# A change to a kernel

A Trainium2 kernel in raw Bass. Each change is traced through the code before it is run; then its result is given, and at the end why.

## The inputs

From the reference program:

~~~python
D_MODEL = 1024
BATCH = 1
SEQ = 256
DEPTH = 1
CHUNK = 64
EPS = 1e-6
D_MIX = D_MODEL
D_A = D_MIX // 2
A_HEADS = 4
A_HEAD_DIM = D_A // A_HEADS
GMLP_BLOCK = 128
D_B = D_MIX - D_A
B_HEADS = 4
B_KEY_DIM = D_B // B_HEADS
B_VAL_DIM = D_B // B_HEADS
D_BK = B_HEADS * B_KEY_DIM
D_BV = B_HEADS * B_VAL_DIM
D_IN = 2 * D_A + 2 * D_BK + 2 * D_BV
N_GROUPS = 4
EXPERTS_PER_GROUP = 8
N_EXPERTS = N_GROUPS * EXPERTS_PER_GROUP
TOP_K_IN_GROUP = 2
D_EXPERT = D_MODEL // 2
MOE_BLOCK = 256
GRID_W = 64
HEAD_DIM = 64
NA_HEADS = 8
NA_WIN_H = 8
NA_WIN_W = 16
GQA_HEADS = 8
GQA_KV_HEADS = 2
Q_BLOCK = 128
ROPE_THETA = 10000.0
PEER_HEADS = 8
PEER_NKEYS = 128
PEER_EXPERTS = PEER_NKEYS * PEER_NKEYS
PEER_QDIM = 256
PEER_HALF = PEER_QDIM // 2
PEER_TOPK = 16
PEER_CHUNK = 128
NA_WIDTH = NA_HEADS * HEAD_DIM
GQA_Q_WIDTH = GQA_HEADS * HEAD_DIM
GQA_KV_WIDTH = GQA_KV_HEADS * HEAD_DIM
IN_WIDTH = sum(IN_SPLITS)
IN_SPLIT_POINTS = tuple(int(p) for p in np.cumsum(IN_SPLITS)[:-1])
def setup_inputs(seed=0):
    out = dict(first_inputs(seed))
    for name, value in second_inputs(seed + 1).items():
        if name != "x":
            out[name + "_2"] = value
    return out
def setup_inputs(seed=0):
    import zlib
    import numpy as np
    out = dict(_drawn_inputs(seed))
    spreads = {}
    factors = {'hgrn_lower_bounds': 3.159,
     'b_group_router': 8.0,
     'b_expert_router': 2.845,
     'gqa_q_norm_g_2': 3.775,
     'gqa_k_norm_g_2': 3.196}
    for name, (base, spread) in spreads.items():
        noise = np.random.default_rng([zlib.crc32(name.encode()), seed]).standard_normal(out[name].shape)
        drawn = base * np.exp(spread * noise) if base else spread * noise
        out[name] = jnp.asarray(drawn.astype(out[name].dtype))
    for name, factor in factors.items():
        out[name] = (out[name] * factor).astype(out[name].dtype)
    return out
~~~

## The kernel

This version passes the check below. Parts that the changes do not touch are left out, as marked.

~~~python
from contextlib import ExitStack
import numpy as np
import concourse.bass as bass
from concourse import mybir
F32 = mybir.dt.float32
F32R = mybir.dt.float32r
U32 = mybir.dt.uint32
I32 = mybir.dt.int32
ALU = mybir.AluOpType
ACT = mybir.ActivationFunctionType
AX_X = mybir.AxisListType.X
P = 128
T = 256
NT = T // P
D = 1024
KD = D // P
EPS = 1e-6
# ... lines 18 to 22 left out
N_EXPERTS = 32
PER_GROUP = N_EXPERTS // N_GROUPS
D_EXPERT = 512
SLOTS = 2 * T
# ... lines 27 to 30 left out
DH = 64
GRID_W = 64
KROWS = T // GRID_W
WIN_W = 16
RPB_H, RPB_W = 15, 31
RPB_ROWS = 2 * KROWS - 1
GQA_HEADS = 8
KV_HEADS = 2
N_QK = GQA_HEADS + KV_HEADS
SCALE = DH ** -0.5
# ... lines 41 to 44 left out
RING = 6
CHUNK_COLS = 4096
IN1_ORDER = (3, 2, 5, 4, 1, 0)
CH_OUT1 = 6
CH_MOE = CH_OUT1 + 2
CH_IN2 = CH_MOE + 3 * N_EXPERTS
IN2_COLS = [(1536, 512), (2048, 256), (0, 512), (512, 512), (1024, 512),
            (2304, 512), (2816, 512), (3328, 512), (3840, 512)]
CH_PROJ = CH_IN2 + len(IN2_COLS)
# ... lines 54 to 61 stand in the diff
WIDTH = {CH_IN2 + i: cols for i, (_, cols) in enumerate(IN2_COLS)}
SPLIT_IN2 = 6
SPLIT_PROJ = SPLIT_IN2 + len(IN2_COLS)
# ... lines 65 to 74 left out
PAIR = [(0, 0), (0, 1), (0, 2), (1, 0), (1, 1), (1, 2)]
PAIRS = N_EXPERTS // 2
# ... lines 77 to 83 stand in the diff
    for name, n in parts:
        out[name] = (at, at + n)
# ... lines 86 to 89 left out
ROW_AT, ROW_N = columns(ROW_PARTS)
# ... lines 91 to 120 left out
def build(nc, dram, out):
    with ExitStack() as ctx:
        place = [16512]
        def keep(name, shape, dt=F32):
            n = 4
            for s in shape[1:]:
                n *= s
            t = nc.alloc_sbuf_tensor_at(name, shape, dt, offset=place[0])
            place[0] += (n + 31) // 32 * 32
            return t
        ARENA = 229344 - 176 * 1024
        ACTS = ARENA + RING * 16384
        def at(name, shape, offset, dt=F32):
            return nc.alloc_sbuf_tensor_at(name, shape, dt, offset=offset)
        def acts(name, shape, kib, dt=F32):
            return at(name, shape, ACTS + int(kib * 1024), dt)
        H_AT = place[0]
        h = keep("h", [P, NT, D])
        NT_AT = place[0]
        nT = keep("nT", [P, KD, T])
        param = keep("param", [P, PARAM_N])
        rows_qk = keep("rows_qk", [P, ROW_AT["b_s"][0]])
        stat_ss = keep("stat_ss", [P, NT])
        stat_ms = keep("stat_ms", [P, NT])
# ... lines 145 to 150 stand in the diff
        w_router = keep("w_router", [P, KD, N_GROUPS + N_EXPERTS])
        def c(name):
# ... lines 153 to 157 left out
        def prs(name):
            a, b = PARAM_AT[name]
            return param[:, a:b]
        def row(name):
            a, b = ROW_AT[name]
            first = ROW_AT["b_s"][0]
            return rows_qk[:, a:b] if b <= first else rows[:, a - first:b - first]
        ident = c("ident")
# ... lines 166 to 168 left out
        ring_rest = [at(f"ring_rest{s}", [P, CHUNK_COLS], ARENA + 16384 * s, F32R) for s in range(RING)]
        def ring_rest8(s):
            return ring_rest[s][:, :].rearrange("p (k f) -> p k f", k=8)
        def ring4(s):
            return ring[s][:, :].rearrange("p (k f) -> p k f", k=4)
        half_lead1 = [at(f"half_lead1{b}", [P, CHUNK_COLS // 2], ARENA + 16384 * IN1_SLOTS + 8192 * b, F32R) for b in range(2)]
        half_lead2 = [at(f"half_lead2{b}", [P, CHUNK_COLS // 2], ARENA + 16384 * LEAD_SLOT + 8192 * b, F32R) for b in range(2)]
# ... lines 176 to 182 stand in the diff
        hB = acts("hB", [P, HEADS, T], 16)
        hD1 = acts("hD1", [P, HEADS, T], 20)
# ... lines 185 to 224 left out
        gain_row = acts("gain_row", [P, D], 76)
# ... lines 226 to 254 left out
        QK = N_QK * DH
# ... lines 256 to 259 left out
        qk = acts("qk", [P, NT, QK], 20)
        vb = acts("vb", [P, NT, KV_HEADS * DH], 78)
        qk_sq = acts("qk_sq", [P, NT, QK], 26)
# ... lines 263 to 305 left out
        gates = at("gates", [P, PICKS], DEAD_AT + 1024)
        dots = at("dots", [P, PICKS], DEAD_AT + 2048)
# ... lines 308 to 315 stand in the diff
        assert place[0] <= ARENA
        two_banks = [ctx.enter_context(nc.psum_tensor(f"bank{2 * i}_{2 * i + 1}", [P, 1024], F32)) for i in range(4)]
        bank = [two_banks[i // 2][:, (i % 2) * 512:(i % 2 + 1) * 512] for i in range(8)]
        def sem(name):
            return ctx.enter_context(nc.semaphore(name))
# ... lines 321 to 325 left out
        h_ready = sem("h_ready")
        stat_sum = sem("stat_sum")
        stat_mean = sem("stat_mean")
        stat_root = sem("stat_root")
        xhat_ready = sem("xhat_ready")
        xhat_turned = sem("xhat_turned")
        nT_act = sem("nT_act")
        nT_dve = sem("nT_dve")
        half_hi = sem("half_hi")
        half_rest = sem("half_rest")
        half_hi_used = sem("half_hi_used")
# ... lines 337 to 369 left out
        gain_in = sem("gain_in")
# ... lines 371 to 394 left out
        y_act = sem("y_act")
# ... lines 396 to 401 left out
        combined = sem("combined")
# ... lines 403 to 407 left out
        p2_done = sem("p2_done")
        p2_act = sem("p2_act")
# ... lines 410 to 442 left out
        gain22_in = sem("gain22_in")
# ... lines 444 to 451 stand in the diff
        best_exp = sem("best_exp")
# ... lines 453 to 461 left out
            def link(ins):
                n[0] += 1
                ins.then_inc(s, 1)
                eng.wait_ge(s, n[0])
# ... lines 466 to 499 left out
        H_COUNT = [0, 4, 8, 10, 14, 18]
        H_COUNT_0 = [0, 4, 7, 9, 14, 17]
        OTHER_TABLES = (2, 4, 5)
        def act_stats(act, n):
            if n in OTHER_TABLES:
                act.wait_ge(stat_root, n)
                act.activation(stat_warm[:, :], stat_sd[:, :], ACT.Sqrt)
            if n == 0:
                act.wait_ge(x_in, 16)
            else:
                act.wait_ge(h_ready, H_COUNT_0[n])
            act.activation(xhat[:, 0, :], h[:, 0, :], ACT.Square, accum_out=stat_ss[:, 0:1]).then_inc(stat_sum, 1)
            act.wait_ge(stat_mean, n + 1)
            act.activation(stat_sd[:, :], stat_ms[:, :], ACT.Sqrt).then_inc(stat_root, 1)
        def dve_stats(dve, link, n):
            if n == 0:
                dve.wait_ge(x_in, 16)
            else:
                dve.wait_ge(h_ready, H_COUNT[n])
            dve.scalar_tensor_tensor(xhat[:, 1, :], h[:, 1, :], 1.0, h[:, 1, :], ALU.mult, ALU.mult,
                                     accum_out=stat_ss[:, 1:2]).then_inc(stat_sum, 1)
            dve.wait_ge(stat_sum, NT * (n + 1))
            dve.tensor_scalar(stat_ms[:, :], stat_ss[:, :], 1.0 / D, EPS, ALU.mult, ALU.add).then_inc(stat_mean, 1)
            dve.wait_ge(stat_root, n + 1)
            link(dve.reciprocal(stat_rs[:, :], stat_sd[:, :]))
        def dve_xhat(dve):
            for t in range(NT):
                dve.tensor_scalar(xhat[:, t, :], h[:, t, :], stat_rs[:, t:t + 1], None,
                                  ALU.mult).then_inc(xhat_ready, 1)
# ... lines 529 to 536 left out
        def act_nT(act, m, gain):
            for b in (0, 2):
                act.wait_ge(xhat_turned, 4 * m + b + 1)
                for k in (2 * b, 2 * b + 1):
                    last = act.activation(nT[:, k, :], bank[b][:, (k % 2) * T:(k % 2 + 1) * T], ACT.Copy,
                                          scale=pr(gain, k))
                last.then_inc(nT_act, 1)
        def dve_nT(dve, m, gain):
            for b in (1, 3):
                dve.wait_ge(xhat_turned, 4 * m + b + 1)
                for k in (2 * b, 2 * b + 1):
                    last = dve.tensor_scalar(nT[:, k, :], bank[b][:, (k % 2) * T:(k % 2 + 1) * T], pr(gain, k),
# ... lines 549 to 555 stand in the diff
                SCORED[a, t] = len(SCORED) + 1
        def token_span(tiles):
            return slice(tiles[0] * P, (tiles[-1] + 1) * P)
# ... lines 559 to 565 stand in the diff
                for k in (2 * b, 2 * b + 1):
                    last = act.activation(nT_hi[:, k, :], bank[b][:, (k % 2) * T:(k % 2 + 1) * T], ACT.Copy,
                                          scale=pr(gain, k))
                last.then_inc(nT_act, 1)
        def dve_nT_rest(dve, m, gain, nT_hi):
            for b in range(4):
                dve.wait_ge(nT_act, SPLIT_TURN[m] + b + 1)
                for k in (2 * b, 2 * b + 1):
                    last = dve.scalar_tensor_tensor(nT_lo[:, k, :], bank[b][:, (k % 2) * T:(k % 2 + 1) * T], pr(gain, k),
                                                    nT_hi[:, k, :].bitcast(F32), ALU.mult, ALU.subtract)
                last.then_inc(nT_dve, 1)
        def wait_nT_split(pe, m):
            pe.wait_ge(nT_act, SPLIT_TURN[m] + 4)
            pe.wait_ge(nT_dve, SPLIT_TURN[m] + 4)
        def half_view(tile, chunk, part):
            width = WIDTH.get(chunk, 512)
            return tile[:, 4 * part * width:4 * (part + 1) * width].rearrange("p (k f) -> p k f", k=4)
        def half_in(tiles, i, half):
            chunk, part = HALVES[i][half]
            return half_view(tiles[slot_of(chunk)], chunk, part)
        def half_lead(i, half):
            return half_view((half_lead1 if i < SPLIT_IN2 else half_lead2)[half], HALVES[i][half][0], 0)
        def act_half(act, i, half):
            n = 2 * i + half
            ring_wait(act, HALVES[i][half][0])
            if n >= 2:
                act.wait_ge(half_hi_used, n - 1)
                act.wait_ge(half_rest, n - 1)
            act.activation(half_lead(i, half), half_in(ring, i, half), ACT.Copy).then_inc(half_hi, 1)
        def pool_half(pool, i, half):
            pool.wait_ge(half_hi, 2 * i + half + 1)
            pool.tensor_tensor(half_in(ring_rest, i, half), half_in(ring, i, half),
                               half_lead(i, half).bitcast(F32), ALU.subtract).then_inc(half_rest, 1)
        def dve_half(dve, i, half):
# ... lines 600 to 609 stand in the diff
                    return pe.matmul(dst, w[:, k, part], x[:, 4 * half + k, :], start=start, stop=stop)
                return pe.matmul(dst, x[:, 4 * half + k, part], w[:, k, :], start=start, stop=stop)
# ... lines 612 to 618 stand in the diff
                begins = ends
            last.then_inc(half_hi_used, 1)
            pe.wait_ge(half_rest, 2 * i + half + 1)
            for dst, by_channel, tile, ends in outs:
                for k in range(4):
                    last = product(dst, by_channel, tile, rest_in, x_hi, k, False, half == 1 and k == 3 and ends)
                if half == 1 and ends:
                    last.then_inc(done, 1)
# ... lines 627 to 631 left out
        def pe_rows(pe, dst, s, t, width=512):
# ... lines 633 to 652 left out
        def _(sp):
            def load(n, src, cols=CHUNK_COLS):
                if n >= IN1_SLOTS:
                    sp.wait_ge(*chunk_read(former(n)))
                sp.dma_start(ring[slot_of(n)][:, 0:cols], src).then_inc(ring_full[slot_of(n)], 16)
# ... lines 658 to 664 left out
            first = ROW_AT["b_s"][0]
# ... lines 666 to 677 left out
            for i in range(RPB_ROWS):
                first = (RPB_H // 2 - (KROWS - 1) + i) * RPB_W + RPB_W // 2
# ... lines 680 to 698 left out
            with sp.Fori(2, PAIRS) as pair:
                reload(0, pair)
                reload(1, pair)
                reload(5, pair - 1)
                reload(3, pair)
# ... lines 704 to 718 stand in the diff
                load(CH_OUT2 + i, dram["w_out_2"][i])
            for i in range(3):
                load(CH_WQ + i, dram["w_q"][i])
            sp.wait_ge(merged_ready, 4)
            sp.dma_start(keysT[:, :, :], dram["keysT"].rearrange("c (a n) -> c a n", n=NKEYS)).then_inc(keys_in, 16)
            sp.dma_start(gain22_row[:, :], dram["gain22_row"].broadcast_to([P, D])).then_inc(gain22_in, 16)
            load(CH_WQ + 3, dram["w_q"][3])
            sp.wait_ge(query_done, 2 * len(QUERIES))
            sp.dma_start(gain_f[:, :], dram["norm_f_g"].broadcast_to([P, D])).then_inc(final_in, 16)
# ... lines 728 to 732 left out
        def _(pool):
# ... lines 734 to 755 left out
            with pool.If(load_most > BLOCK):
                def many_copies(e, peeled):
                    first = pool.value_load(starts_i[0:1, bass.ds(e, 1)], min_val=0, max_val=SLOTS)
                    for b in range(BLOCKS_MAX):
                        if b or not peeled:
                            pool.wait_ge(many_up, e * BLOCKS_MAX + b)
                        pool.tensor_copy(x_blk[0][:, :, :], xs[:, :, bass.ds(first + b * BLOCK, BLOCK)]).then_inc(x_ready, 1)
# ... lines 763 to 765 left out
            with pool.Else():
                def expert_input(e, j, peeled):
                    first = pool.value_load(starts_i[0:1, bass.ds(e, 1)], min_val=0, max_val=SLOTS)
                    if not peeled:
                        pool.wait_ge(w_used, 2 * e - 2)
                    pool.tensor_copy(x_blk[j][:, :, :], xs[:, :, bass.ds(first, BLOCK)]).then_inc(x_ready, 1)
                for j in range(2):
                    expert_input(j, j, True)
                with pool.Fori(1, PAIRS) as pair:
                    for j in range(2):
                        expert_input(2 * pair + j, j, False)
            for i in range(PICKS):
                unit, b = i // TOPK, i % ROWS_HELD
                if i % TOPK == 0:
# ... lines 780 to 786 stand in the diff
        @block.scalar
        def _(act):
            link = chain(act, act_step)
            act_stats(act, 0)
            act.wait_ge(const_in, 32)
            act_nT_lead(act, 0, "gain1", nT_hi1)
            act.wait_ge(half_hi, 1)
            act_half(act, 0, 1)
            act.wait_ge(lb_diff, 1)
            act.activation(lb[:, :], lbd[:, :], ACT.Sigmoid).then_inc(lb_sig, 1)
            for use, dst in enumerate((hF, hF, hQ, hQ, hG, hG)):
# ... lines 798 to 800 left out
                act.wait_ge(proj_done, use + 1)
                half = use % 2
                act.activation(dst[:, 2 * half:2 * half + 2, :].rearrange("p a t -> p (a t)"),
                               bank[IN1_BANK[use]][:, :], ACT.Sigmoid).then_inc(proj_act, 1)
# ... lines 805 to 841 left out
            for t in range(NT):
                act.activation(gex[:, t, :], lg[:, t, 0:N_GROUPS], ACT.Exp, bias=gneg[:, t:t + 1],
                               accum_out=gsum[:, t:t + 1]).then_inc(gsum_ready, 1)
# ... lines 845 to 848 left out
            for k in range(0, KD, 2):
                act.wait_ge(gather_done, k + 1)
                act.activation(xs[:, k, 0:SLOTS], bank[GATHER_BANK[k]][:, :], ACT.Copy,
                               scale=pr("gain2", k)).then_inc(xs_act, 1)
# ... lines 853 to 858 left out
            with act.If(load_most > BLOCK):
                def many_scalar(e, peeled):
                    first = act.value_load(starts_i[0:1, bass.ds(e, 1)], min_val=0, max_val=SLOTS)
                    for b in range(BLOCKS_MAX):
# ... lines 863 to 871 left out
                        act.activation(y_many[:, 0:512], bank[6][0:BLOCK, :], ACT.Copy).then_inc(y_act, 1)
                        act.wait_ge(y_act, n + 1)
                        act.wait_ge(y_dve, n + 1)
                        act.dma_start(y_sorted[bass.ds(first + b * BLOCK, BLOCK)], y_many[:, :]).then_inc(many_stored, 16)
                for half in range(2):
                    act.wait_ge(many_turned, half + 1)
                    act.activation(slot_wt[:, 2 * half:2 * half + 2, :].rearrange("p s t -> p (s t)"),
                                   bank[4 + half][:, :], ACT.Copy).then_inc(many_weighted, 1)
# ... lines 880 to 882 left out
                act.wait_ge(many_stored, 16 * N_EXPERTS * BLOCKS_MAX)
# ... lines 884 to 886 left out
            with act.Else():
                def silu(e, j):
                    act.wait_ge(w_used, 2 * e + 2)
                    act.activation(hid[j][BLOCK:P, :], bank[j][0:BLOCK, :], ACT.Silu).then_inc(sil_ready, 1)
                def turned(e, j):
# ... lines 892 to 903 stand in the diff
                        copy_out(0, 0)
                    turned(e, e)
                with act.Fori(1, PAIRS) as pair:
                    for j in range(2):
                        e = 2 * pair + j
# ... lines 909 to 932 stand in the diff
            for half in range(2):
                act_half(act, SPLIT_IN2 + 3, half)
            act_half(act, SPLIT_IN2 + 4, 0)
            for i in range(2):
                act.wait_ge(p2_done, 6 + i)
                act.activation(kaT[:, 2 * i:2 * i + 2, :].rearrange("p a t -> p (a t)"), bank[1 + i][:, :],
                               ACT.Copy).then_inc(p2_act, 1)
            for i in range(2):
                act.wait_ge(qk_turned, i + 1)
                act.activation(qbT[:, 2 * i:2 * i + 2, :].rearrange("p a t -> p (a t)"), bank[5 + i][:, :],
                               ACT.Copy).then_inc(qbT_ready, 1)
            act_half(act, SPLIT_IN2 + 4, 1)
            act_half(act, SPLIT_IN2 + 5, 0)
            for i in range(NA_HEADS):
                act.wait_ge(ta_ready, i + 1)
                for t in range(NT):
                    act.activation(prob_a[:, t, :], prob_a[:, t, :], ACT.Exp, bias=top_a[:, t:t + 1],
                                   accum_out=sum_a[:, t:t + 1]).then_inc(ea_ready, 1)
# ... lines 951 to 953 left out
                for t in range(NT):
                    act.activation(prob_b[:, t, :], bank[1][:, t * T:(t + 1) * T], ACT.Exp, bias=top_b[:, t:t + 1],
                                   scale=SCALE, accum_out=sum_b[:, t:t + 1]).then_inc(eb_ready, 1)
# ... lines 957 to 960 left out
                if i % 2:
                    dst = sga if i < 4 else sgb
                    for b in range(2):
                        use = i - 1 + b
# ... lines 965 to 974 left out
                act.activation(y_hi[1][other, i // 2, :], bank[4][other, 0:T], ACT.Copy).then_inc(y_high, 1)
# ... lines 976 to 980 left out
            def high_merged(i):
                act.wait_ge(merged_ready, i + 1)
                act.activation(sg_hi[:, 2 * i:2 * i + 2, :], sga[:, 2 * i:2 * i + 2, :], ACT.Copy).then_inc(merged_hi, 1)
# ... lines 984 to 986 left out
            act_half(act, SPLIT_OUT2, 0)
            high_merged(1)
            act_half(act, SPLIT_OUT2, 1)
            high_merged(2)
            act_half(act, SPLIT_OUT2 + 1, 0)
            high_merged(3)
            act_half(act, SPLIT_OUT2 + 1, 1)
# ... lines 994 to 1000 stand in the diff
                last.then_inc(nT_act, 1)
            turned_rows(0)
            act.wait_ge(h_ready, H_COUNT[4])
            act.activation(xhat[:, 0, :], h[:, 0, :], ACT.Square, accum_out=stat_ss[:, 0:1]).then_inc(stat_sum, 1)
            turned_rows(1)
            act.wait_ge(stat_mean, 5)
            act.activation(stat_sd[:, :], stat_ms[:, :], ACT.Sqrt).then_inc(stat_root, 1)
            def query_out(j):
# ... lines 1009 to 1011 left out
                for e in range(2):
                    act.wait_ge(query_done, 2 * j + e + 1)
                    act.activation(qT[j % 2][:, e, tok], bank[QUERY_BANK[e]][:, tok],
                                   ACT.Copy).then_inc(q_ready, 1)
            def score_out(j):
                a, tiles = QUERIES[j]
                act.wait_ge(score_done, j + 1)
                for t in tiles:
                    act.activation(sc[:, a, t, :, :].rearrange("p e n -> p (e n)"),
                                   bank[SCORE_BANK[j % 2]][:, 2 * t * NKEYS:2 * (t + 1) * NKEYS],
                                   ACT.Copy, scale=stat_rs[:, t:t + 1]).then_inc(score_ready, 1)
            def gate_powers(unit):
                act.wait_ge(best_ready, unit + 1)
                part = slice(unit * TOPK, (unit + 1) * TOPK)
                act.activation(gates[:, part], best[:, part], ACT.Exp, bias=best_neg[:, unit:unit + 1],
                               accum_out=best_sum[:, unit:unit + 1]).then_inc(best_exp, 1)
            def pick_diag(i):
# ... lines 1029 to 1032 left out
                link(act.activation(hidden[:, one], gelus[:, one], ACT.Copy, scale=gates[:, one]))
                if i >= DIAGS:
                    act.wait_ge(row_used, i - DIAGS + 1)
                act.activation(diags[i % DIAGS][:, :], ident, ACT.Copy, scale=hidden[:, one]).then_inc(diag_ready, 1)
            def final_square(t):
                act.wait_ge(h_ready, H_COUNT[4] + 2 * t + 1)
                act.activation(squares[:, 0:512], h[:, t, 0:512], ACT.Square, accum_out=stat_ss[:, t:t + 1]).then_inc(stat_sum, 1)
            def final_root(t):
# ... lines 1041 to 1047 stand in the diff
                score_out(j)
            for unit in range(ROUTED_AHEAD):
# ... lines 1050 to 1065 left out
        def _(pe):
# ... lines 1067 to 1069 left out
            def whole(i, outs, done):
                for half in range(2):
                    pe_half(pe, i, half, outs, done)
            for n, part in enumerate(IN1_ORDER):
# ... lines 1074 to 1078 left out
                if part in (4, 1):
                    outs = [(bank[banks[t]][:, :], False, t, True) for t in range(NT)]
                else:
                    outs = [(bank[banks[m // 2]][:, (m % 2) * T:(m % 2 + 1) * T], True, m, m % 2 == 1) for m in range(4)]
# ... lines 1083 to 1254 left out
            with pe.Else():
# ... lines 1256 to 1271 left out
                def down(e, pair, j, first):
                    pe.wait_ge(ring_full[W_SLOT[3 * j + 2]], pair_fill(pair, 3 * j + 2))
                    pe.wait_ge(hT_ready, e + 1)
                    if not first:
                        pe.wait_ge(y_act, e)
                    expert_out_both(bank[3], W_SLOT[3 * j + 2], hT[j]).then_inc(down_done, 2)
                def combine(pair, first, last):
# ... lines 1279 to 1284 stand in the diff
                        if last:
                            ins.then_inc(combined, 1)
                    if not last:
                        ins.then_inc(combined, 1)
# ... lines 1289 to 1291 left out
                gate_and_up(1, 0, 1, True)
                down(0, 0, 0, True)
# ... lines 1294 to 1317 stand in the diff
            pe.wait_ge(p2_act, 3)
            for i in range(2):
                for a in (2 * i, 2 * i + 1):
                    for t in range(NT):
                        o = (a % 2) * T + t * P
                        last = pe.transpose(bank[5 + i][:, o:o + P], qk[:, t, a * P:(a + 1) * P], ident)
# ... lines 1324 to 1343 left out
            def both_scores(i):
                for t in range(NT):
                    first = score(bank[0], qaT, kaT, i // 2, i, t)
# ... lines 1347 to 1494 left out
        def _(dve):
            link = chain(dve, dve_step)
            dve_stats(dve, link, 0)
            dve_xhat(dve)
            ring_wait(dve, HALVES[0][0][0])
# ... lines 1500 to 1505 stand in the diff
            dve.wait_ge(proj_act, 2)
            for hd in range(HEADS):
                last = dve.tensor_scalar(hF[:, hd, :], hF[:, hd, :], omlb[:, hd:hd + 1], lb[:, hd:hd + 1],
                                         ALU.mult, ALU.add)
            link(last)
            dve.tensor_scalar(hK[:, :, :], hF[:, :, :], -1.0, 1.0, ALU.mult, ALU.add).then_inc(f_ready, 1)
            for use, dst in ((2, hQ), (3, hQ), (4, hG), (5, hG)):
                dve.wait_ge(proj_act, use + 1)
                half = use % 2
                view = dst[:, 2 * half:2 * half + 2, :].rearrange("p a t -> p (a t)")
                dve.tensor_tensor(view, bank[IN1_BANK[use]][:, :], view, ALU.mult).then_inc(proj_dve, 1)
# ... lines 1517 to 1660 left out
                dve.tensor_scalar(xs[:, k, 0:SLOTS], bank[GATHER_BANK[k]][:, :], pr("gain2", k), None,
                                  ALU.mult).then_inc(xs_dve, 1)
# ... lines 1663 to 1686 left out
            with dve.Else():
# ... lines 1688 to 1691 left out
                def share_of(pair, first):
# ... lines 1693 to 1698 left out
                    dve.tensor_tensor(share[:, 0, :], share[:, 0, :], share[:, 1, :], ALU.add).then_inc(share_ready, 1)
# ... lines 1700 to 1712 left out
            dve.wait_ge(w_used, 2 * N_EXPERTS)
            for i, gain in enumerate(("qgain", "kgain")):
                for t in range(NT):
                    cs = c("cos")[:, t * DH:(t + 1) * DH]
                    sn = c("sin")[:, t * DH:(t + 1) * DH]
                    dve.tensor_tensor(cos_gain[:, i, t, :], cs, row(gain), ALU.mult)
# ... lines 1719 to 1745 stand in the diff
            rest_half(3)
            window_bias(1)
            rest_half(4)
            dve.wait_ge(p2_act, 3)
            link(dve.tensor_reduce(qk_ss[:, :], qk_sq[:, :, :].rearrange("p t (a d) -> p (t a) d", d=DH), AX_X, ALU.add))
            dve.tensor_scalar(qk_ss[:, :], qk_ss[:, :], 1.0 / DH, EPS, ALU.mult, ALU.add).then_inc(qk_ms, 1)
            dve.wait_ge(qk_sd, 1)
            link(dve.reciprocal(qk_rs[:, :], qk_rs[:, :]))
            heads = qk[:, :, :].rearrange("p t (a d) -> p (t a) d", d=DH)
            link(dve.tensor_tensor(heads, heads, spread(qk_rs[:, :].unsqueeze(2), [P, NT * N_QK, DH]), ALU.mult))
            rest_half(5)
# ... lines 1757 to 1836 left out
            def low_merged(i):
                part = slice(2 * i, 2 * i + 2)
                dve.wait_ge(merged_hi, i + 1)
                dve.tensor_tensor(sg_lo[:, part, :], sga[:, part, :], sg_hi[:, part, :].bitcast(F32), ALU.subtract).then_inc(merged_lo, 1)
# ... lines 1841 to 1850 left out
            rest_half(16 + NA_HEADS)
            rest_half(17 + NA_HEADS)
            def add_out2(half):
                for t in range(NT):
                    dve.wait_ge(out2_done, 2 * half + t + 1)
# ... lines 1856 to 1862 stand in the diff
                last.then_inc(nT_dve, 1)
            add_out2(0)
            turned_rows(0)
            add_out2(1)
            dve.wait_ge(h_ready, H_COUNT[4])
            dve.scalar_tensor_tensor(xhat[:, 1, :], h[:, 1, :], 1.0, h[:, 1, :], ALU.mult, ALU.mult,
                                     accum_out=stat_ss[:, 1:2]).then_inc(stat_sum, 1)
            turned_rows(1)
# ... lines 1871 to 1878 stand in the diff
                    dve.scalar_tensor_tensor(two_banks[X_BANKS[t]][:, part], h[:, t, part], stat_rs[:, t:t + 1], gain22_row[:, part],
                                             ALU.mult, ALU.mult).then_inc(x_row_ready, 1)
# ... lines 1881 to 1969 left out
def layouts(inputs):
# ... lines 1971 to 1974 left out
    def by_chunk(w):
        return by_partition(w.reshape(D, -1, 512).transpose(1, 0, 2))
    def by_half(w):
        return np.concatenate([by_partition(w[:, :, c:c + 512])[0] for c in (0, 512)], axis=1)
    def across(a):
        return a.reshape(-1, P).T
    out = {
        "x": g["x"][0],
        "const": constants(),
# ... lines 1984 to 1990 stand in the diff
        "w_sT": g["gmlp_w_s"][0].transpose(2, 0, 1).reshape(P, HEADS * P),
# ... lines 1992 to 2010 left out
def kernel(**inputs):
# ... lines 2012 to 2015 left out
    dram = {k: nc.dram_tensor(f"in_{k}", v.shape, mybir.dt.from_np(v.dtype), kind="ExternalInput").ap()
# ... lines 2017 to 2021 left out
~~~

## The check

Each version is built for the chip and then run in the instruction-level simulator with its race detector on. The run must end, and the outputs must be finite and agree with the reference within bounds. A version can fail by a data race, a semaphore race, a deadlock, NaN or inf, wrong values, a read of memory that it has not written, or a refusal by the build. The simulator fills memory that was never written with NaN and refuses most reads of bytes that still belong to an earlier tile.

## Change 1, to the kernel above

~~~diff
--- before.py
+++ after.py
@@ -54,8 +54,8 @@
 CH_OUT2 = CH_PROJ + 2
 CH_WQ = CH_OUT2 + 2
 CH_END = CH_WQ + 4
-LEAD_SLOT = 1
-BLOCK2_SLOTS = (2, 3, 4, 5, 0)
+LEAD_SLOT = 3
+BLOCK2_SLOTS = (2, 5, 0, 4, 1)
 IN1_SLOTS = 4
 HALVES = ([((n, 0), (n, 1)) for n in range(6)] + [((CH_IN2 + i, 0), (CH_IN2 + i, 1)) for i in range(len(IN2_COLS))]
           + [((CH_PROJ, c), (CH_PROJ + 1, c)) for c in range(2)] + [((CH_OUT2, k), (CH_OUT2 + 1, k)) for k in range(2)])
@@ -77,7 +77,7 @@
 CONST_PARTS = [("ident", P), ("iota", SLOTS), ("window", GRID_W), ("cos", NT * DH), ("sin", NT * DH),
                ("causal", P), ("scanmask", T), ("before", P), ("ones", P), ("group", N_EXPERTS), ("first_key", N_EXPERTS), ("pair_key", N_EXPERTS // 2)]
 PARAM_PARTS = [("gain1", KD), ("vgain", HEADS), ("lb0", HEADS), ("lb1", HEADS), ("ogain", HEADS),
-               ("gain2", KD), ("gain12", KD), ("gain22", KD)]
+               ("gain2", KD), ("gain12", KD), ("gain22", KD), ("gainf", KD)]
 ROW_PARTS = [("qgain", DH), ("kgain", DH), ("b_s", HEADS * P), ("b_router", N_GROUPS + N_EXPERTS)]
 def columns(parts):
     at, out = 0, {}
@@ -145,6 +145,10 @@
         stat_sd = keep("stat_sd", [P, NT])
         stat_warm = keep("stat_warm", [P, NT])
         stat_rs = keep("stat_rs", [P, NT])
+        stat_ss2 = keep("stat_ss2", [P, NT])
+        stat_rs1 = keep("stat_rs1", [P, NT])
+        raw_scale = keep("raw_scale", [P, NT])
+        gain_both = keep("gain_both", [P, KD])
         const = keep("const", [P, CONST_N])
         DEAD_AT = place[0] - 4 * (CONST_N - CONST_AT["causal"][0])
         rows = keep("rows", [P, ROW_N - ROW_AT["b_s"][0]])
@@ -176,7 +180,10 @@
         nT_hi1 = at("nT_hi1", [P, KD, T], ARENA + 16384 * (IN1_SLOTS + 1), F32R)
         nT_hi = at("nT_hi", [P, KD, T], DEAD_AT, F32R)
         nT_lo = at("nT_lo", [P, KD, T], NT_AT, F32R)
+        raw_hi = acts("raw_hi", [P, KD, T], 44, F32R)
+        raw_lo = acts("raw_lo", [P, KD, T], 8, F32R)
         xhat = acts("xhat", [P, NT, D], 0)
+        squares4 = acts("squares4", [P, 2 * NT, D], 20)
         mixT = acts("mixT", [P, 8, T], 0)
         hF = acts("hF", [P, HEADS, T], 8)
         hK = acts("hK", [P, HEADS, T], 12)
@@ -308,8 +315,10 @@
         gelus = at("gelus", [P, PICKS], DEAD_AT + 3072)
         hidden = at("hidden", [P, PICKS], DEAD_AT + 4096)
         diags = [at(f"diags{b}", [P, P], DEAD_AT + 5120 + 512 * b) for b in range(DIAGS)]
-        ROWS_AT = ([ACTS + 8192 * b for b in range(5)] + [ARENA + 16384 * 4 + 8192 * b for b in range(2)]
-                   + [ARENA + 16384 * LEAD_SLOT + 8192 * b for b in range(2)] + [ARENA + 16384 * 5 + 8192 * b for b in range(2)])
+        OUT2_LAST = BLOCK2_SLOTS[(CH_OUT2 + 1 - CH_IN2) % len(BLOCK2_SLOTS)]
+        WQ_FIRST = BLOCK2_SLOTS[(CH_WQ - CH_IN2) % len(BLOCK2_SLOTS)]
+        ROWS_AT = ([ACTS + 8192 * b for b in range(5)] + [ARENA + 16384 * OUT2_LAST + 8192 * b for b in range(2)]
+                   + [ARENA + 16384 * LEAD_SLOT + 8192 * b for b in range(2)] + [ARENA + 16384 * WQ_FIRST + 8192 * b for b in range(2)])
         held = [at(f"held{b}", [P, 2 * D], ROWS_AT[b]) for b in range(ROWS_HELD)]
         gain_f = at("gain_f", [P, D], NT_AT)
         assert DEAD_AT + 4 * KD * T <= qk_ss_at
@@ -444,8 +453,9 @@
         q_ready = sem("q_ready")
         score_done = sem("score_done")
         score_ready = sem("score_ready")
+        gained = sem("gained")
         row_turned = sem("row_turned")
-        row_scale = sem("row_scale")
+        scale_ready = sem("scale_ready")
         x_row_ready = sem("x_row_ready")
         row_of_ready = sem("row_of_ready")
         best_ready = sem("best_ready")
@@ -549,7 +559,7 @@
                                              None, ALU.mult)
                 last.then_inc(nT_dve, 1)
         WHOLE_TURN = {1: 6}
-        ROWS_TURN = 10
+        ROWS_TURN = 12
         SCORED = {}
         for a, tiles in QUERIES:
             for t in tiles:
@@ -559,7 +569,8 @@
         def wait_nT(eng, m):
             eng.wait_ge(nT_act, WHOLE_TURN[m])
             eng.wait_ge(nT_dve, WHOLE_TURN[m])
-        SPLIT_TURN = {0: 0, 2: 6}
+        SPLIT_TURN = {0: 0, 2: 8}
+        RAW_TURN = 6
         def act_nT_lead(act, m, gain, nT_hi):
             for b in range(4):
                 act.wait_ge(xhat_turned, 4 * m + b + 1)
@@ -600,10 +611,11 @@
             dve.wait_ge(half_hi, 2 * i + half + 1)
             dve.tensor_tensor(half_in(ring_rest, i, half), half_in(ring, i, half),
                               half_lead(i, half).bitcast(F32), ALU.subtract).then_inc(half_rest, 1)
-        def pe_half(pe, i, half, outs, done):
+        def pe_half(pe, i, half, outs, done, raw=False):
             rest_in = half_in(ring_rest, i, half)
             lead_in = half_lead(i, half)
-            x_hi = nT_hi1 if i < SPLIT_IN2 else nT_hi
+            x_hi = raw_hi if raw else nT_hi1 if i < SPLIT_IN2 else nT_hi
+            x_lo = raw_lo if raw else nT_lo
             def product(dst, by_channel, tile, w, x, k, start, stop):
                 part = slice(tile * P, (tile + 1) * P)
                 if by_channel:
@@ -612,7 +624,7 @@
             pe.wait_ge(half_hi, 2 * i + half + 1)
             begins = True
             for dst, by_channel, tile, ends in outs:
-                for x in (x_hi, nT_lo):
+                for x in (x_hi, x_lo):
                     for k in range(4):
                         start = begins and half == 0 and x is x_hi and k == 0
                         last = product(dst, by_channel, tile, lead_in, x, k, start, False)
@@ -704,15 +716,20 @@
                 reload(4, pair)
                 reload(2, pair)
             reload(5, PAIRS - 1)
+            def load_in2(i):
+                first, width = IN2_COLS[i]
+                load(CH_IN2 + i, dram["w_in_2"][:, KD * first:KD * (first + width)], KD * width)
+            load_in2(0)
             sp.wait_ge(w_used, 2 * N_EXPERTS)
             sp.wait_ge(rpb_spread, 16 * RPB_ROWS)
+            load_in2(1)
             for r in range(KROWS):
                 t, lo = r // 2, (r % 2) * GRID_W
                 first = KROWS - 1 - r
                 sp.dma_start(rel_bias[lo:lo + GRID_W, t, :, :],
                              rpb_wide[:, :, first:first + KROWS, :].rearrange("c a k d -> c a (k d)")).then_inc(bias_in, 16)
-            for i, (first, width) in enumerate(IN2_COLS):
-                load(CH_IN2 + i, dram["w_in_2"][:, KD * first:KD * (first + width)], KD * width)
+            for i in range(2, len(IN2_COLS)):
+                load_in2(i)
             for i, name in enumerate(("w_proj_a", "w_proj_b")):
                 load(CH_PROJ + i, dram[name])
             for i in range(2):
@@ -780,7 +797,7 @@
                     pool.wait_ge(row_of_ready, unit + 1)
                 if i >= ROWS_HELD:
                     pool.wait_ge(row_used, i - ROWS_HELD + 1)
-                elif ROWS_AT[b] >= ARENA + 16384 * 5 and ROWS_AT[b] < ACTS:
+                elif b >= 9:
                     pool.wait_ge(*chunk_read(CH_WQ))
                 pool.indirect_dma_start(held[b][:, :], None, dram["uv"],
                                         bass.IndirectOffsetOnAxis(ap=row_of[:, i:i + 1], axis=0)).then_inc(row_full[b], 16)
@@ -892,12 +909,13 @@
                     act.wait_ge(hid_turned, e + 1)
                     act.activation(hT[j][:, :, :].rearrange("p f s -> p (f s)"), bank[2][:, 0:4 * BLOCK],
                                    ACT.Copy).then_inc(hT_ready, 1)
-                def copy_out(e, j):
+                def copy_out(e, j, each=False):
                     act.wait_ge(down_done, 2 * e + 2)
                     for half in range(2):
                         last = act.activation(y_pair[j * BLOCK:(j + 1) * BLOCK, half * 512:(half + 1) * 512],
                                               bank[3][half * BLOCK:(half + 1) * BLOCK, :], ACT.Copy)
-                    last.then_inc(y_act, 1)
+                        if half or each:
+                            last.then_inc(y_act, 1)
                 for e in range(2):
                     silu(e, e)
                     if e:
@@ -909,24 +927,45 @@
                         silu(e, j)
                         copy_out(e - 1, 1 - j)
                         turned(e, j)
-                copy_out(N_EXPERTS - 1, 1)
-            act_stats(act, 2)
-            act_stats(act, 3)
+                copy_out(N_EXPERTS - 1, 1, True)
             act_half(act, SPLIT_IN2 + 0, 0)
             act_half(act, SPLIT_IN2 + 0, 1)
+            act.wait_ge(stat_root, 2)
+            act.activation(stat_warm[:, :], stat_sd[:, :], ACT.Sqrt)
+            def raw_lead(part):
+                act.wait_ge(row_turned, part + 1)
+                for k in range(4 * part, 4 * part + 4):
+                    last = act.activation(raw_hi[:, k, :], bank[k // 2][:, (k % 2) * T:(k % 2 + 1) * T], ACT.Copy,
+                                          scale=gain_both[:, k:k + 1])
+                last.then_inc(nT_act, 1)
+            raw_lead(0)
+            act.wait_ge(h_ready, H_COUNT[2])
+            for t in range(NT):
+                act.activation(squares4[:, t, :], h[:, t, :], ACT.Square, accum_out=stat_ss[:, t:t + 1]).then_inc(stat_sum, 1)
+                if t == 0:
+                    raw_lead(1)
+            for t in range(NT):
+                act.wait_ge(gained, t + 1)
+                act.activation(squares4[:, NT + t, :], xhat[:, t, :], ACT.Square, accum_out=stat_ss2[:, t:t + 1]).then_inc(stat_sum, 1)
+            act_half(act, SPLIT_IN2 + 1, 0)
+            for n in range(2):
+                act.wait_ge(stat_mean, 3 + n)
+                act.activation(stat_sd[:, :], stat_ms[:, :], ACT.Sqrt).then_inc(stat_root, 1)
+            act_half(act, SPLIT_IN2 + 1, 1)
             act_nT_lead(act, 2, "gain12", nT_hi)
-            for half in range(2):
-                act_half(act, SPLIT_IN2 + 1, half)
+            act.wait_ge(scale_ready, 1)
             for t in range(NT):
                 act.wait_ge(p2_done, t + 1)
-                act.activation(qk_sq[:, t, 0:512], bank[4 + t][:, :], ACT.Square)
-                act.activation(qk[:, t, 0:512], bank[4 + t][:, :], ACT.Copy).then_inc(p2_act, 1)
+                act.activation(qk_sq[:, t, 0:512], bank[4 + t][:, :], ACT.Square, scale=raw_scale[:, t:t + 1])
+                act.activation(qk[:, t, 0:512], bank[4 + t][:, :], ACT.Copy, scale=raw_scale[:, t:t + 1]).then_inc(p2_act, 1)
             act_half(act, SPLIT_IN2 + 2, 0)
             act.wait_ge(p2_done, 3)
             kv = bank[6][:, :].rearrange("p (t f) -> p t f", t=NT)
-            act.activation(qk_sq[:, :, 512:], kv[:, :, 0:KV_HEADS * DH], ACT.Square)
-            act.activation(qk[:, :, 512:], kv[:, :, 0:KV_HEADS * DH], ACT.Copy)
-            act.activation(vb[:, :, :], kv[:, :, KV_HEADS * DH:], ACT.Copy).then_inc(p2_act, 1)
+            for t in range(NT):
+                act.activation(qk_sq[:, t, 512:], kv[:, t, 0:KV_HEADS * DH], ACT.Square, scale=raw_scale[:, t:t + 1])
+                act.activation(qk[:, t, 512:], kv[:, t, 0:KV_HEADS * DH], ACT.Copy, scale=raw_scale[:, t:t + 1])
+                last = act.activation(vb[:, t, :], kv[:, t, KV_HEADS * DH:], ACT.Copy, scale=raw_scale[:, t:t + 1])
+            last.then_inc(p2_act, 1)
             act_half(act, SPLIT_IN2 + 2, 1)
             act.wait_ge(qk_ms, 1)
             act.activation(qk_rs[:, :], qk_ss[:, :], ACT.Sqrt).then_inc(qk_sd, 1)
@@ -994,7 +1033,7 @@
             act.wait_ge(stat_root, 4)
             act.activation(stat_warm[:, :], stat_sd[:, :], ACT.Sqrt)
             def turned_rows(part):
-                act.wait_ge(row_turned, part + 1)
+                act.wait_ge(row_turned, part + 3)
                 for k in (4 * part, 4 * part + 1):
                     last = act.activation(nT[:, k, :], bank[ROW_BANK[k // 2]][:, (k % 2) * T:(k % 2 + 1) * T], ACT.Copy,
                                           scale=pr("gain22", k))
@@ -1041,7 +1080,7 @@
                 act.wait_ge(stat_mean, 5 + t + 1)
                 act.activation(stat_sd[:, t:t + 1], stat_ms[:, t:t + 1], ACT.Sqrt).then_inc(stat_root, 1)
             query_out(0)
-            act.wait_ge(row_scale, 1)
+            act.wait_ge(scale_ready, 2)
             score_out(0)
             for j in range(1, QUERIED_AHEAD):
                 query_out(j)
@@ -1279,6 +1318,8 @@
                     pe.wait_ge(share_ready, 2 * pair + 2)
                     pe.wait_ge(y_act, 2 * pair + 2)
                     for use in range(4):
+                        if last and use == 2:
+                            pe.wait_ge(y_act, N_EXPERTS + 1)
                         half, t = divmod(use, NT)
                         ins = pe.matmul(bank[4 + use][:, :], share[:, 0, t * P:(t + 1) * P], y_pair[:, half * 512:(half + 1) * 512],
                                         start=first, stop=last)
@@ -1294,24 +1335,54 @@
                 turn(1, 1, False)
                 for j in range(2):
                     gate_and_up(2 + j, 1, j, False)
-                    if j:
-                        combine(0, True, False)
                     down(1 + j, j, 1 - j, False)
                     turn(2 + j, j, False)
+                    if j == 0:
+                        combine(0, True, False)
                 with pe.Fori(2, PAIRS) as pair:
                     for j in range(2):
                         e = 2 * pair + j
                         gate_and_up(e, pair, j, False)
-                        if j:
-                            combine(pair - 1, False, False)
                         down(e - 1, pair - 1 + j, 1 - j, False)
                         turn(e, j, False)
+                        if j == 0:
+                            combine(pair - 1, False, False)
                 down(N_EXPERTS - 1, PAIRS - 1, 1, False)
                 combine(PAIRS - 1, False, True)
+            def turn_raw(part):
+                for t in range(NT):
+                    pe.wait_ge(h_ready, H_COUNT[1] + 2 * part + t + 1)
+                    for k in range(4 * part, 4 * part + 4):
+                        o = (k % 2) * T + t * P
+                        last = pe.transpose(bank[k // 2][:, o:o + P], h[:, t, k * P:(k + 1) * P], ident)
+                last.then_inc(row_turned, 1)
+            turn_raw(0)
+            outs = [(bank[4 + t][:, :], False, t, True) for t in range(NT)]
+            w = half_lead(SPLIT_IN2, 0)
+            pe.wait_ge(half_hi, 2 * SPLIT_IN2 + 1)
+            pe.wait_ge(nT_act, RAW_TURN + 1)
+            for t in range(NT):
+                for k in range(4):
+                    pe.matmul(bank[4 + t][:, :], raw_hi[:, k, t * P:(t + 1) * P], w[:, k, :], start=(k == 0), stop=False)
+            turn_raw(1)
+            pe.wait_ge(nT_dve, RAW_TURN + 1)
+            for t in range(NT):
+                for k in range(4):
+                    last = pe.matmul(bank[4 + t][:, :], raw_lo[:, k, t * P:(t + 1) * P], w[:, k, :], start=False, stop=False)
+            last.then_inc(half_hi_used, 1)
+            w = half_in(ring_rest, SPLIT_IN2, 0)
+            pe.wait_ge(half_rest, 2 * SPLIT_IN2 + 1)
+            for t in range(NT):
+                for k in range(4):
+                    pe.matmul(bank[4 + t][:, :], raw_hi[:, k, t * P:(t + 1) * P], w[:, k, :], start=False, stop=False)
+            pe.wait_ge(nT_act, RAW_TURN + 2)
+            pe.wait_ge(nT_dve, RAW_TURN + 2)
+            pe_half(pe, SPLIT_IN2, 1, outs, p2_done, raw=True)
+            outs = [(bank[6][:, t * 256:(t + 1) * 256], False, t, t == NT - 1) for t in range(NT)]
+            pe_half(pe, SPLIT_IN2 + 1, 0, outs, p2_done, raw=True)
             pe_turn(pe, 2)
+            pe_half(pe, SPLIT_IN2 + 1, 1, outs, p2_done, raw=True)
             wait_nT_split(pe, 2)
-            whole(SPLIT_IN2 + 0, [(bank[4 + t][:, :], False, t, True) for t in range(NT)], p2_done)
-            whole(SPLIT_IN2 + 1, [(bank[6][:, t * 256:(t + 1) * 256], False, t, t == NT - 1) for t in range(NT)], p2_done)
             for i, banks in ((2, (7, 0)), (3, (1, 2))):
                 whole(SPLIT_IN2 + i, [(bank[banks[m // 2]][:, (m % 2) * T:(m % 2 + 1) * T], True, m, m % 2 == 1) for m in range(4)], p2_done)
             pe.wait_ge(qk_roped, 1)
@@ -1500,6 +1571,7 @@
             dve.tensor_copy(half_lead(0, 0), half_in(ring, 0, 0)).then_inc(half_hi, 1)
             dve.wait_ge(const_in, 32)
             dve.tensor_tensor(lbd[:, :], prs("lb0"), prs("lb1"), ALU.subtract).then_inc(lb_diff, 1)
+            dve.tensor_tensor(gain_both[:, :], prs("gain12"), prs("gainf"), ALU.mult)
             dve_nT_rest(dve, 0, "gain1", nT_hi1)
             dve.wait_ge(lb_sig, 1)
             link(dve.tensor_scalar(omlb[:, :], lb[:, :], -1.0, 1.0, ALU.mult, ALU.add))
@@ -1719,27 +1791,53 @@
                     for half in range(2):
                         last = dve.tensor_tensor(halves(sin_gain[:, i, t, :], half), halves(sn, half),
                                                  halves(row(gain), 1 - half), ALU.mult)
-            for use in range(4):
-                half, t = divmod(use, NT)
-                dve.wait_ge(combined, PAIRS + use)
-                dst = h[:, t, half * 512:(half + 1) * 512]
-                dve.tensor_tensor(dst, bank[4 + use][:, :], dst, ALU.add).then_inc(h_ready, 1)
-            dve_stats(dve, link, 2)
+            def rest_half(n):
+                dve_half(dve, SPLIT_IN2 + n // 2, n % 2)
+            def add_moe(half):
+                for t in range(NT):
+                    dve.wait_ge(combined, PAIRS + 2 * half + t)
+                    dst = h[:, t, half * 512:(half + 1) * 512]
+                    dve.tensor_tensor(dst, bank[4 + 2 * half + t][:, :], dst, ALU.add).then_inc(h_ready, 1)
+            def with_gain(t):
+                dve.tensor_tensor(xhat[:, t, :], h[:, t, :], gain_row[:, :], ALU.mult).then_inc(gained, 1)
+            def raw_rest(part):
+                dve.wait_ge(nT_act, RAW_TURN + part + 1)
+                for k in range(4 * part, 4 * part + 4):
+                    last = dve.scalar_tensor_tensor(raw_lo[:, k, :], bank[k // 2][:, (k % 2) * T:(k % 2 + 1) * T], gain_both[:, k:k + 1],
+                                                    raw_hi[:, k, :].bitcast(F32), ALU.mult, ALU.subtract)
+                last.then_inc(nT_dve, 1)
             dve.wait_ge(gain_in, 16)
-            for t in range(NT):
-                dve.scalar_tensor_tensor(h[:, t, :], h[:, t, :], stat_rs[:, t:t + 1], gain_row[:, :],
-                                         ALU.mult, ALU.mult).then_inc(h_ready, 1)
-            dve_stats(dve, link, 3)
+            add_moe(0)
+            dve.wait_ge(half_rest, 2 * SPLIT_IN2)
+            rest_half(0)
+            add_moe(1)
+            dve.wait_ge(h_ready, H_COUNT[2])
+            with_gain(0)
+            raw_rest(0)
+            with_gain(1)
+            raw_rest(1)
+            rest_half(1)
+            dve.wait_ge(stat_sum, 3 * NT)
+            dve.tensor_scalar(stat_ms[:, :], stat_ss[:, :], 1.0 / D, EPS, ALU.mult, ALU.add).then_inc(stat_mean, 1)
+            dve.wait_ge(stat_root, 3)
+            link(dve.reciprocal(stat_rs1[:, :], stat_sd[:, :]))
+            dve.wait_ge(stat_sum, 4 * NT)
+            link(dve.tensor_tensor(stat_ss2[:, :], stat_ss2[:, :], stat_rs1[:, :], ALU.mult))
+            link(dve.tensor_tensor(stat_ss2[:, :], stat_ss2[:, :], stat_rs1[:, :], ALU.mult))
+            dve.tensor_scalar(stat_ms[:, :], stat_ss2[:, :], 1.0 / D, EPS, ALU.mult, ALU.add).then_inc(stat_mean, 1)
+            dve.wait_ge(gained, NT)
+            dve.wait_ge(row_turned, 2)
+            for t in range(NT):
+                dve.tensor_scalar(h[:, t, :], xhat[:, t, :], stat_rs1[:, t:t + 1], None, ALU.mult).then_inc(h_ready, 1)
+            dve.wait_ge(stat_root, 4)
+            link(dve.reciprocal(stat_rs[:, :], stat_sd[:, :]))
+            dve.tensor_tensor(raw_scale[:, :], stat_rs1[:, :], stat_rs[:, :], ALU.mult).then_inc(scale_ready, 1)
+            dve.wait_ge(h_ready, H_COUNT[3])
             dve_xhat(dve)
             dve_nT_rest(dve, 2, "gain12", nT_hi)
-            def rest_half(n):
-                dve_half(dve, SPLIT_IN2 + n // 2, n % 2)
             def window_bias(t):
                 view = rel_bias[:, t, :, :].rearrange("p a (k c) -> p (a k) c", k=KROWS)
                 return dve.tensor_tensor(view, view, spread(c("window").unsqueeze(1), [P, NA_HEADS * KROWS, GRID_W]), ALU.add)
-            dve.wait_ge(half_rest, 2 * SPLIT_IN2)
-            rest_half(0)
-            rest_half(1)
             dve.wait_ge(bias_in, 16 * KROWS)
             window_bias(0)
             rest_half(2)
@@ -1856,7 +1954,7 @@
                     dst = h[:, t, half * 512:(half + 1) * 512]
                     dve.tensor_tensor(dst, bank[OUT2_BANK[2 * half + t]][:, :], dst, ALU.add).then_inc(h_ready, 1)
             def turned_rows(part):
-                dve.wait_ge(row_turned, part + 1)
+                dve.wait_ge(row_turned, part + 3)
                 for k in (4 * part + 2, 4 * part + 3):
                     last = dve.tensor_scalar(nT[:, k, :], bank[ROW_BANK[k // 2]][:, (k % 2) * T:(k % 2 + 1) * T], pr("gain22", k),
                                              None, ALU.mult)
@@ -1871,8 +1969,8 @@
             dve.wait_ge(stat_sum, 5 * NT)
             dve.tensor_scalar(stat_ms[:, :], stat_ss[:, :], 1.0 / D, EPS, ALU.mult, ALU.add).then_inc(stat_mean, 1)
             dve.wait_ge(stat_root, 5)
-            dve.reciprocal(stat_rs[:, :], stat_sd[:, :]).then_inc(row_scale, 1)
-            dve.wait_ge(row_scale, 1)
+            dve.reciprocal(stat_rs[:, :], stat_sd[:, :]).then_inc(scale_ready, 1)
+            dve.wait_ge(scale_ready, 2)
             def x_rows(t):
                 for half in range(2):
                     part = slice(half * 512, (half + 1) * 512)
@@ -1984,7 +2082,7 @@
         "param": np.concatenate([
             across(g["norm1_gain"][0]), across(g["gmlp_v_gain"][0]), across(g["hgrn_lower_bounds"][0]),
             across(g["hgrn_lower_bounds"][1]), across(g["hgrn_out_gain"][0]), across(g["norm2_gain"][0]),
-            across(g["norm1_g_2"][0]), across(g["norm2_g_2"][0])], axis=1),
+            across(g["norm1_g_2"][0]), across(g["norm2_g_2"][0]), across(g["final_gain"])], axis=1),
         "rows": np.concatenate([g["gqa_q_norm_g_2"][0], g["gqa_k_norm_g_2"][0], g["gmlp_b_s"][0].reshape(-1),
                                 g["b_group_router"][0], g["b_expert_router"][0]])[None],
         "w_in": by_chunk(g["w_in"][0]),
~~~

### Trace

1. Diff, in order.
 - Slots: `LEAD_SLOT` 1 to 3, `BLOCK2_SLOTS` to (2, 5, 0, 4, 1).
 - `gainf` adds 8 parameter columns. New keeps: `stat_ss2`, `stat_rs1`, `raw_scale`, `gain_both`.
 - `raw_hi` (acts 44), `raw_lo` (acts 8), `squares4` (acts 20).
 - `ROWS_AT` is computed from slots. Semaphores `gained` and `scale_ready` are added. `ROWS_TURN` becomes 12, `SPLIT_TURN[2]` becomes 8, `RAW_TURN` is 6.
 - `pe_half` gains `raw`. On sp, `load_in2(0)` and `load_in2(1)` move earlier. The Pool test becomes `b >= 9`.
 - ACT: last `copy_out` increments `y_act` twice; raw leads, squares and scaled evacuations are added. `row_turned` waits move to `part + 3`.
 - PE: `combine` moves to j == 0; `turn_raw`, raw products in banks 4, 5, 6, and `pe_turn(pe, 2)` between two `pe_half` calls.
 - DVE: `gain_both`, `add_moe`, `with_gain`, `raw_rest`, `rest_half(0)` and `rest_half(1)` earlier, new statistics.
 - Host: `final_gain` joins `param`.

2. Do the held rows land on the right slots? `CH_OUT2 + 1 - CH_IN2` = 12, modulo 5 = 2, slot 0. `CH_WQ - CH_IN2` = 13, modulo 5 = 3, slot 4. Rows 9 and 10 lie in slot 4, and `b >= 9` selects exactly these for `chunk_read(CH_WQ)`. Closed.

3. Space: from 16512, h and nT reach 32896, param (224) 33120, rows_qk (512) 33632, nine small statistics tiles and `gain_both` (320 counting 32 B each, ten tiles less none over) about 33950, const (6720) about 40670, rows (2192) about 42860, w_router (1152) about 44010. ARENA is 49120. Step correction: the statistics tiles are eight (256 B) plus `gain_both` (32 B), so the sum is 33920 before const and 43984 at the end, 5136 B free. Omitted lines may hold further keeps and define `qk_ss_at`; growth is only 160 B, so no refusal can be drawn from this.

4. Last expert copy: 31 earlier `copy_out` calls give `y_act` 31, and the last gives 32 and 33. `combine(15)` waits 32 for uses 0 and 1 (columns 0:512) and `N_EXPERTS + 1` = 33 for uses 2 and 3. Counts close. `combined` reaches 15 + 4 = 19, and `add_moe` waits 16, 17, 18, 19.

5. Moved `combine(pair - 1)`: can `y_pair` be overwritten while it is read? `copy_out(2 * pair)` follows `silu(2 * pair + 1)`, which needs `w_used` from a gate_and_up that PE issues after the combine. The Trainium skill (TensorE) says MATMULs start and complete in program order, so the reads are over. The DVE loop holding `share_of` is left out; whether `share_ready` comes early enough there is not decidable.

6. PSUM reuse: `turn_raw(0)` waits `h_ready` 5 and 6, so DVE has read banks 4 and 5 before raw products start there. `turn_raw(1)` waits 7 and 8, which frees 6 and 7. Banks 2 and 3 were released by `hT_ready` and by `y_act` 33. DVE reads banks 0 and 1 in `raw_rest(0)` only after `nT_act` 7, so ACT and DVE do not meet in a bank.

7. Is `gain_both` written before use? DVE writes it after `const_in` 32; ACT reads it after `row_turned` 1, which follows `h_ready` 6 from later DVE work. Ordered.

8. Statistics: `stat_sum` goes 4 to 6 (squares of h) to 8 (squares of gained rows). `stat_mean` 3 and 4 match ACT's `3 + n`; `stat_ms` is rewritten only after `stat_root` 3. h is rewritten after `row_turned` 2 and `stat_sum` 8. The value rs1² · mean(h²g²) is the second norm's mean square. Closed.

9. Now the half-product counters. Each pe_half waits `half_hi` and `half_rest` at `2 * i + half + 1`. The first six chunks leave 12 in each. ACT's halves for chunk 6 give `half_hi` 13 and 14. DVE waits `half_rest` 12, then `rest_half(0)` gives 13 and `rest_half(1)` gives 14.

10. PE: raw_lo products give `half_hi_used` 13 after `nT_dve` 7; the rest products wait `half_rest` 13. `pe_half(pe, SPLIT_IN2, 1, outs, p2_done, raw=True)` waits `half_hi` 14 and `half_rest` 14, both available. ACT's `act_half(act, SPLIT_IN2 + 1, 0)` waits 13 of `half_hi_used` and `half_rest` and gives `half_hi` 15. All progress so far.

11. Next on PE: `pe_half(pe, SPLIT_IN2 + 1, 0, outs, p2_done, raw=True)`, i = 7, half = 0. It waits `half_hi` 15, runs the lead products, then executes `pe.wait_ge(half_rest, 2 * i + half + 1)`, that is 15. Who raises `half_rest` to 15? On DVE it is `rest_half(2)` = `dve_half(dve, SPLIT_IN2 + 1, 0)`. The diff moved only `rest_half(0)` and `rest_half(1)`; `rest_half(2)` stays after `dve_nT_rest(dve, 2, "gain12", nT_hi)` and `window_bias(0)`.

12. Can DVE reach it? `dve_nT_rest` with m = 2 first waits `nT_act` at `SPLIT_TURN[2] + 0 + 1` = 9. `nT_act` stands at 8 after the two raw leads. The ninth comes from `act_nT_lead(act, 2, ...)`, which waits `xhat_turned` at 4 * 2 + 0 + 1 = 9. The turns for m = 0 and 1 leave 8. The ninth must come from `pe_turn(pe, 2)`, which stands after the blocked `pe_half` on PE.

13. Could Pool supply the fifteenth? `pool_half` increments the same semaphore, but DVE's `half_rest` 12 wait before `rest_half(0)` marks the handover, and DVE itself performs the half in question through `rest_half(2)`. Its `half_hi` 15 is no obstacle; its place in the queue is. A PE queue cannot pass a matmul order, and the wait sits before `pe_turn`. The cycle is PE waits DVE, DVE waits ACT, ACT waits PE.

14. Could ACT escape earlier? `act_half(act, SPLIT_IN2 + 1, 1)` needs `half_hi_used` 14, which PE did give; ACT then stops in `act_nT_lead`. DVE passes both norms, writes h and `xhat`, and stops at `nT_act` 9. The cycle exists on every schedule.

15. Remaining: scaled `qk`, `vb` evacuations wait `scale_ready` 1, and `gain_row` (acts 76 to 80) is read before `vb` (acts 78) is written. Other tenants of acts 44 and 20 are left out.

16. The forecast rests on steps 11 to 13: a certain three-engine cycle over `half_rest` 15, `nT_act` 9 and `xhat_turned` 9, with nothing printed that fails earlier.

Verdict before the run: it deadlocks (chance of passing: 4 in 100).

### Result

The version deadlocked.

~~~text
DeadlockException: Deadlock detected!
simulate(): machine quiescent with 60 timeline(s) still parked — deadlock:
  core 0 I-2096: parked on SemWait { wait: SyncWait { sync_type: semaphore, id: 115, ant_name: Some("xhat_turned"), wait_mode: sem_ge_imm, wait_value: Some(9), wait_reg: None }, receive_overhead_ns: 8 }
  core 0 I-362: parked on SemWait { wait: SyncWait { sync_type: semaphore, id: 192, ant_name: Some("p2_done"), wait_mode: sem_ge_imm, wait_value: Some(3), wait_reg: None }, receive_overhead_ns: 0 }
  core 0 I-6252: parked on SemWait { wait: SyncWait { sync_type: semaphore, id: 119, ant_name: Some("half_rest"), wait_mode: sem_ge_imm, wait_value: Some(15), wait_reg: None }, receive_overhead_ns: 29 }
[cut]
~~~

## Trying a fix

Steps 11 to 13 found this fault. The first line's `xhat_turned` 9 is ACT's wait in `act_nT_lead`, and the third's `half_rest` 15 is PE's in `pe_half(pe, SPLIT_IN2 + 1, 0, ...)`. The second line's `p2_done` 3 is likely `sp` waiting to refill that chunk's slot; the rest is cut.

~~~diff
--- before.py
+++ after.py
@@ -1834,4 +1834,5 @@
             dve.tensor_tensor(raw_scale[:, :], stat_rs1[:, :], stat_rs[:, :], ALU.mult).then_inc(scale_ready, 1)
             dve.wait_ge(h_ready, H_COUNT[3])
+            rest_half(2)
             dve_xhat(dve)
             dve_nT_rest(dve, 2, "gain12", nT_hi)
@@ -1841,5 +1842,4 @@
             dve.wait_ge(bias_in, 16 * KROWS)
             window_bias(0)
-            rest_half(2)
             rest_half(3)
             window_bias(1)
~~~

`rest_half(2)` needs only `half_hi` 15, which ACT gives before its statistics roots, so `half_rest` reaches 15 and PE goes on to `pe_turn(pe, 2)`. `rest_half(3)` stays behind `dve_nT_rest`, but its PE reader stands after the turn, and the totals do not change. The main risk is a race that the deadlock hid, over `raw_hi`, `raw_lo` or `squares4` against tiles in left-out lines. Chance of passing: 76 in 100.

The patched version passed the check.

The run confirms that the ring of waits is gone and that no race over `raw_hi`, `raw_lo` or `squares4` was found in the branches that ran; the patched version was not run on a chip. The patch cures the fault, moves one subtraction, `rest_half(2)`, and adds no wait. DVE's `dve_xhat` now stands behind that subtraction. Moving PE's half product below `pe_turn(pe, 2)` would break the ring too, but was not tried. The reading of `p2_done` 3 rests on left-out lines.

## Why change 1 failed

The deciding rule comes from the code: each engine takes its stream in order, so a wait in front of the work that its own producer needs closes a ring that no schedule opens.

In the kernel before the change, `pe_turn(pe, 2)` and `wait_nT_split(pe, 2)` preceded every block 2 product, so the late rest halves did no harm.

A chip would hang too, as the Trainium skill (Debugging Trainium Hangs) lists unsatisfiable semaphore waits as a cause; not run there.

The trace in hindsight. The forecast was right, and steps 11 to 13 decided it.

Step 3 is false: "the end 43984, 5136 B free". `rows` takes 2192 B, which `keep` rounds up to 2208, so the sum is 44000 and 5120 B are free. Its first count, "nine small statistics tiles", it corrected itself to eight.

Step 13's claim that Pool does not supply the fifteenth `half_rest` rested on left-out lines; the park at 15 settles it. The built program settles step 3's doubt about space. The `share_of` doubt in step 5 and the other tenants in step 15 are answered by the patched version, which keeps all those lines and passed, for the branch of the expert block that its inputs took; the printed text does not show which branch that was.

To carry over. When a change moves part of an engine's work ahead of a turn or handover that other engines wait on, list each semaphore value that the moved work needs and check that its producer's queue reaches that increment without waiting for the same turn.
